# A change to a kernel

A Trainium2 kernel in raw Bass. Each change is traced through the code before it is run; then its result is given, and at the end why.

## The inputs

From the reference program:

~~~python
D_MODEL = 1024
BATCH = 1
SEQ = 256
DEPTH = 4
CHUNK = 64
N_META = 16
QBLOCK = 128
FRONT_PAD = QBLOCK - N_META
N_MIXERS = 3
N_DN_LAYERS = (DEPTH + 2) // 3
N_DA_LAYERS = (DEPTH + 1) // 3
N_LRU_LAYERS = DEPTH // 3
EPS = 1e-6
DN_HEADS = 8
DN_HEAD_K = 128
DN_HEAD_V = 128
DN_QK = DN_HEADS * DN_HEAD_K
DN_V = DN_HEADS * DN_HEAD_V
DN_CONV = 4
DN_CONV_CH = 2 * DN_QK + DN_V
DN_IN = DN_CONV_CH + DN_V + 2 * DN_HEADS
DA_HEADS = 8
DA_HEAD = D_MODEL // (2 * DA_HEADS)
DA_QK = DA_HEADS * 2 * DA_HEAD
DA_V = DA_HEADS * 2 * DA_HEAD
DA_IN = 2 * DA_QK + DA_V
N_BUCKETS = 32
MAX_DISTANCE = 128
NEG_INF = -1e30
LRU_WIDTH = D_MODEL
LRU_BLOCKS = 4
LRU_BLOCK = LRU_WIDTH // LRU_BLOCKS
LRU_CONV = 4
LRU_C = 8.0
D_FF = 4 * D_MODEL
DEPTH_2 = 2
GRID_W = 64
CTX_LEN = 256
N_MOD = 9
D_FF_2 = 2816
RMS_EPS = 1e-6
A_HEADS = 8
A_KV_HEADS = 2
A_HEAD_DIM = 64
WINDOW = 128
BLOCK = WINDOW
ROPE_BASE = 10000.0
B_HEADS = 4
B_DK = 64
B_DV = 128
B_GATE_RANK = 16
B_GATE_NORM = 16.0
def setup_inputs(seed=0):
    out = dict(first_inputs(seed))
    for name, value in second_inputs(seed + 1).items():
        if name != "x":
            out[name + "_2"] = value
    return out
def setup_inputs(seed=0):
    import zlib
    import numpy as np
    out = dict(_drawn_inputs(seed))
    spreads = {}
    factors = {'da_lam_q1': 2.842,
     'da_lam_k1': 4.405,
     'da_lam_q2': 2.797,
     'da_lam_k2': 3.946,
     'lru_conv_b': 4.257,
     'lru_b_rgate': 38.15,
     'lru_b_igate': 8.0,
     'b_mod_2': 4.04,
     'b_a_f_2': 6.511,
     'b_a_b_2': 8.0,
     'sink_2': 23.07,
     'gla_g_2': 7.163,
     'pool_scale_2': 3.338}
    for name, (base, spread) in spreads.items():
        noise = np.random.default_rng([zlib.crc32(name.encode()), seed]).standard_normal(out[name].shape)
        drawn = base * np.exp(spread * noise) if base else spread * noise
        out[name] = jnp.asarray(drawn.astype(out[name].dtype))
    for name, factor in factors.items():
        out[name] = (out[name] * factor).astype(out[name].dtype)
    return out
~~~

## The kernel

This version passes the check below. Parts that the changes do not touch are left out, as marked.

~~~python
from contextlib import ExitStack
import math
import numpy as np
import concourse.bass as bass
from concourse import mybir
F32 = mybir.dt.float32
F32R = mybir.dt.float32r
ALU = mybir.AluOpType
ACT = mybir.ActivationFunctionType
AX = mybir.AxisListType.X
T1 = 272
CHS = [(0, 16), (16, 128), (144, 128)]
RB = 400
# ... lines 14 to 46 left out
def constants():
# ... lines 48 to 76 left out
    b[:, 0, 128:256] = np.where(q <= r, 0.0, -1e30)
    b[:, 1, 0:128] = np.where(q >= r, 0.0, -1e30)
# ... lines 79 to 86 left out
    for g, w in enumerate((2, 4, 8, 16)):
# ... lines 88 to 92 left out
    put("onehot", (np.arange(32)[:, None] == t5_buckets()[None, :]).astype(np.float32))
# ... lines 94 to 143 left out
class Queue:
    def __init__(self, sem, chain):
        self.sem, self.chain, self.n, self.ops, self.seen = sem, chain, 0, [], {}
    def wait(self, *after):
        for t in after:
            if t is None:
                continue
            if isinstance(t, list):
                self.wait(*t)
                continue
            s, v = t
            if self.seen.get(id(s), 0) < v:
                self.seen[id(s)] = v
                self.ops.append(lambda e, s=s, v=v: e.wait_ge(s, v))
    def do(self, fn, *after):
        self.wait(*after)
        if self.chain and self.n:
            self.wait((self.sem, self.n))
        self.n += 1
        self.ops.append(lambda e: fn(e).then_inc(self.sem, 1))
        return self.sem, self.n
    def now(self):
        return (self.sem, self.n) if self.n else None
def build(nc, ins, out):
    with ExitStack() as ctx:
# ... lines 169 to 176 left out
        with nc.sbuf_tensor("UOV", [128, 8192], F32) as uov:
# ... lines 178 to 180 left out
        UOV = uov[:, :]
# ... lines 182 to 184 left out
        HID = sb("HID", 22 * 512)
        SCR = sb("SCR", 12 * 1024)
        CONA = SCR[:, 9216:9216 + NCON[1]]
        CONB = SCR[:, 9216 + NCON[1]:9216 + NCON[1] + NCON[2]]
        SM = sb("SM", 944)
        RBUF = sb("RBUF", 2 * 512)
        TMP = sb("TMP", 4 * 512)
# ... lines 192 to 197 left out
        fscr = nc.dram_tensor("fscr", (8, RB), F32, kind="Internal")
        fscr = fscr.ap()
# ... lines 200 to 202 left out
        s_par, s_x, s_f, s_bias, s_w2, s_ctx, s_con, s_out = (sem(n) for n in ("s_par", "s_x", "s_f", "s_bias", "s_w2", "s_ctx", "s_con", "s_out"))
        V, A, G, M = Queue(s_v, True), Queue(s_a, True), Queue(s_p, True), Queue(s_t, False)
        S = Queue(None, False)
        def dma(dst, src, s, *after):
            S.wait(*after)
            S.ops.append(lambda e: e.dma_start(dst, src).then_inc(s, 16))
        def everyone():
            return [V.now(), A.now(), G.now(), M.now()]
# ... lines 211 to 213 left out
        def con(name, rows=128, a=0, b=None):
            which, o, w = CCOL[name]
            return (CON, CONA, CONB, SCR)[which][0:rows, o + a:o + (w if b is None else b)]
        ident, ones = con("ident"), con("ones")
# ... lines 218 to 220 left out
        def take():
            while bank_free[bank_n[0] % 8] == "out":
                bank_n[0] += 1
            i = bank_n[0] % 8
            bank_n[0] += 1
            f = bank_free[i]
            bank_free[i] = "out"
            return i, PS[:, i, :], f
        def give(i, tok):
            bank_free[i] = tok
        blocks = weight_order()
        wpos = {}
        W_ = {"dma": 0, "split": 0, "used": 0, "pool": 2}
# ... lines 234 to 237 left out
        def pump():
            while W_["dma"] < len(blocks) and (W_["dma"] < RAW or W_["dma"] - RAW in raw_free):
                j = W_["dma"]
                name, k, n, split = blocks[j]
                i = j % RAW
                o = wpos.get(name, 0)
                wpos[name] = o + 128 * k * n
                dma(WR[:, i * 1024:i * 1024 + k * n], ins[name][o:o + 128 * k * n].rearrange("(p w) -> p w", p=128),
                    s_ring[i], raw_free.get(j - RAW))
                raw_tok[j] = (s_ring[i], 16 * (j // RAW + 1))
                W_["dma"] += 1
        def ahead():
            pump()
            while W_["split"] < min(len(blocks), W_["used"] + WS):
                j = W_["split"]
                name, k, n, split = blocks[j]
                if split:
# ... lines 255 to 258 left out
                    ta = act(hi, src, ACT.Copy, raw_tok[j], ws_free.get(j - WS))
                    tb = tt(lo, src, hi.bitcast(F32), ALU.subtract, ta, q=G if j % 4 < W_["pool"] else V)
# ... lines 261 to 270 left out
        def give_raw(j, tok):
            raw_free[j] = tok
            ws_free[j] = ws_free.get(j - WS)
            W_["used"] = j + 1
            pump()
        def gemm(name, K, N, rh, rl, rtok, evac, late=None, each=None, cols=None, lag=1, pool=0):
            W_["pool"] = pool
            kgs = groups(K // 128, 8)
            for m in range(N // 128):
                i, ps, free = take()
                for gi, (k0, k1) in enumerate(kgs):
# ... lines 282 to 286 left out
                    M.wait(ws_tok[j], free if gi == 0 else None)
                    for k in range(k0, k1):
                        M.wait(rtok(k))
# ... lines 290 to 293 left out
                        for p, (w, r) in enumerate(((hi, h), (hi, l), (lo, h))):
                            fn = (lambda e, o=ps[:, 0:n], l=w[:, k - k0, :], r=r, st=k == 0 and p == 0,
                                  sp=k == K // 128 - 1 and p == 2: e.matmul(o, l, r, start=st, stop=sp))
                            if k == k1 - 1 and p == 2:
                                mt = M.do(fn)
                            else:
                                M.ops.append(fn)
# ... lines 301 to 310 left out
        def mms(lst, *after):
            M.wait(*after)
            for n, (o, l, r, st, sp) in enumerate(lst):
                fn = lambda e, o=o, l=l, r=r, st=st, sp=sp: e.matmul(o, l, r, start=st, stop=sp)
                if n == len(lst) - 1:
                    return M.do(fn)
                M.ops.append(fn)
        def transposes(lst, *after):
            M.wait(*after)
            for n, (o, x) in enumerate(lst):
                k = x.shape[0]
                base = 0
                fn = lambda e, o=o, x=x, k=k: e.transpose(o, x, con("ident")[0:k, 0:k])
                if n == len(lst) - 1:
                    return M.do(fn)
                M.ops.append(fn)
        def act(o, i, f, *after, **kw):
            return A.do(lambda e: e.activation(o, i, f, **kw), *after)
        def tt(o, a, b, op, *after, q=None):
            return (q or V).do(lambda e: e.tensor_tensor(o, a, b, op), *after)
        def ts(o, a, s1, s2, op0, op1, *after, q=None):
            if op1 is None:
                return (q or V).do(lambda e: e.tensor_scalar(o, a, s1, None, op0), *after)
            return (q or V).do(lambda e: e.tensor_scalar(o, a, s1, s2, op0, op1), *after)
        def stt(o, a, s, b, op0, op1, *after):
            return V.do(lambda e: e.scalar_tensor_tensor(out=o, in0=a, scalar=s, in1=b, op0=op0, op1=op1), *after)
        def bc(ap, n):
            return ap.unsqueeze(len(ap.shape)).broadcast_to(list(ap.shape) + [n])
        def rev(ap):
            w = ap.shape[1]
            return bass.AP(tensor=ap.tensor, offset=ap.offset + w - 1, ap=[list(ap.ap[0]), [-1, w]])
# ... lines 342 to 345 left out
        def tmp(w):
            i = tmp_n[0] % 4
            tmp_n[0] += 1
            return i, TMP[:, i * 512:i * 512 + w], tmp_free[i]
        rb_n = [0]
        rb_free = [None, None]
        eps_ap = SM[:, 943:944]
        class Norm:
# ... lines 354 to 356 left out
            def add(self, k, src, tok):
                if self.i is None:
                    self.i, ps, free = take()
                    self.ps = ps
                    M.wait(free)
# ... lines 362 to 365 left out
                else:
                    o, l = self.ps[0:16, 0:self.T], con("sel")[:, 15 - k:31 - k]
                self.mt = mms([(o, l, sq, self.n == 0, self.n == self.count - 1)], st)
                tmp_free[ti] = self.mt
                self.n += 1
            def rstd(self, scale):
# ... lines 372 to 378 left out
                return ri, r, V.do(lambda e: e.reciprocal(r, r), t1)
        def spread(r, h, T, *after):
            i, ps, free = take()
            mt = mms([(ps[:, 0:T], ident[0:16, h:h + 1].broadcast_to([16, 128]), r, True, True)], free, *after)
            return i, ps[:, 0:T], mt
        dma(PAR, ins["par"], s_par)
        dma(CON, ins["con"], s_par)
        dma(HB, ins["xt"].rearrange("p (k t) -> p k t", k=8), s_x)
        V.wait(PARS)
        A.wait(PARS)
        G.wait(PARS)
        M.wait(PARS)
        V.do(lambda e: e.memset(eps_ap, 1e-6))
        A.wait(V.now())
# ... lines 393 to 396 left out
        def split_into(pieces):
            out, pend = [], None
            def low(p):
                ti, x, hi, lo, ta, n = p
                tb = tt(lo, x, hi.bitcast(F32), ALU.subtract, ta, q=G if n % 3 == 2 else V)
                tmp_free[ti] = [ta, tb]
                out.append([ta, tb])
            for n, (hi, lo, raw, T, waits) in enumerate(pieces):
                ti, x, tf = tmp(T)
                t = raw(x, tf)
                ta = act(hi, x, ACT.Copy, t, waits)
# ... lines 408 to 423 left out
        def hhook(wname=None, wi=0, second=False):
            nrm[0] = Norm(T1, 8)
            nu.update(toks=[None] * 8, second=second)
            def f(m):
                if wname is not None:
                    w = par(wname, wi + m)
                    hi, lo = UH[:, upos(m, second)], UL[:, upos(m, second)]
                    ta = act(hi, HB[:, m, :], ACT.Copy, htok[m], u_free[0], scale=w)
                    tb = stt(lo, HB[:, m, :], w, hi.bitcast(F32), ALU.mult, ALU.subtract, ta)
                    nu["toks"][m] = [ta, tb]
                nrm[0].add(m, HB[:, m, :], htok[m])
            return f
        def begin():
            ri, r, t = nrm[0].rstd(1.0 / 1024)
            second, toks = nu["second"], nu["toks"]
            rb_busy[0] = ri
            return (lambda k: UH[:, upos(k, second)], lambda k: UL[:, upos(k, second)], lambda k: toks[k], r, t)
        def end():
            rb_free[rb_busy[0]] = V.now()
        rb_busy = [0]
# ... lines 444 to 449 stand in the diff
        AW = SCR[:, 8192:10240].rearrange("p (a n) -> p a n", a=2)
        AC = SCR[:, 10240:12288].rearrange("p (c n) -> p c n", c=2)
        ad = {"dma": 0, "end": 0, "n": 0, "reduce": None, "open": None}
        aw_free = [None, None]
        ac_free = [None, None]
        def adaln_load():
            j = ad["dma"]
            if j >= ad["end"] or j >= ad["n"] + 2:
                return
            o = 131072 * j
            dma(AW[:, j % 2, :], ins["w_mod"][o:o + 131072].rearrange("(p w) -> p w", p=128), s_mod[j % 2],
                aw_free[j % 2], ad["open"])
            ad["dma"] += 1
        def adaln_reduce():
# ... lines 464 to 467 left out
            for c in range(2 if l == 0 and blk < 5 else 1):
                base = 72 * (c if l == 0 else 2) + 8 * blk
                for half in range(2):
                    i, ps, free = take()
# ... lines 472 to 474 left out
                    t = V.do(lambda e, o=dst, i_=ps.rearrange("p (a n) -> p a n", a=4): e.tensor_reduce(o, i_, AX, ALU.add), mt)
# ... lines 476 to 499 left out
        def adaln_during(steps, slabs):
            ad["open"] = everyone()
            ad["end"] += steps
# ... lines 503 to 510 left out
        def mlp(l):
# ... lines 512 to 515 left out
            old = everyone()
            each = adaln_during((24, 16, 16, 16)[l], 60)
            def ev(m, ps, t):
                ti, x, tf = tmp(T1)
                t1 = stt(x, ps[:, 0:T1], 0.0, r, ALU.max, ALU.mult, t, tf, rt)
                pend[m] = (ti, x, t1)
                return t1
            def square(m):
                ti, x, t1 = pend.pop(m)
                act(x, x, ACT.Square, t1)
                t2 = act(HH[:, m, :], x, ACT.Copy, *old)
                t4 = tt(HL[:, m, :], x, HH[:, m, :].bitcast(F32), ALU.subtract, t2, *old, q=G)
# ... lines 528 to 533 stand in the diff
            gemm("mlp_w2", 4096, 1024, lambda k: HH[:, k, :], lambda k: HL[:, k, :], lambda k: ht[k], add_h,
                 late=hhook("norm_mix", 8 * l + 8) if l < 3 else hhook(), each=each, pool=1)
            adaln_reduce()
        def head_norm(O, n, T, pre, wcol, extra, ot):
            N_ = Norm(T, n, rows=True)
            for h in range(n):
                N_.add(h, O(h), ot(h))
            ri, r, t = N_.rstd(1.0 / 128)
            if pre != 1.0:
                t = ts(r, r, pre, None, ALU.mult, None)
            sp = {}
# ... lines 545 to 552 left out
            rb_free[ri] = M.now()
# ... lines 554 to 556 left out
        CV = SCR[:, 11 * 1024:11 * 1024 + 2 * 276].rearrange("p (a t) -> p a t", a=2)
        def conv(ps, t, r, wcol, dst, bias=None, after=()):
# ... lines 559 to 562 left out
            if bias is None:
                t2 = act(dst, c[:, 3:3 + T1], ACT.Copy, t1, *after, scale=wcol(3))
# ... lines 565 to 570 left out
        def clear_cv():
            t = everyone()
            cv_free[0] = cv_free[1] = V.do(lambda e: e.memset(CV[:, :, 0:3], 0.0), *t)
# ... lines 574 to 580 left out
        def deltanet(layer, slot):
            rh, rl, rtok, rr, rt = begin()
            old = everyone()
            X = HID[:, 0:32 * T1].rearrange("p (k t) -> p k t", k=32)
            clear_cv()
            xt = [None] * 32
            BT = SM[:, 32:56].rearrange("p (c h) -> p c h", c=3)
            GT = SM[:, 56:80].rearrange("p (c h) -> p c h", c=3)
            EA = SM[:, 80:88]
            AB = SM[:, 88:112].rearrange("p (c h) -> p c h", c=3)
            BA = SM[0:16, 400:400 + T1]
            st = {}
            def gates(t):
                i, ps, free = take()
                mt = transposes([(ps[0:C, 16 * c:16 * c + 16], BA[:, t0:t0 + C]) for c, (t0, C) in enumerate(CHS)], free, t)
                pv = ps[:, 0:48].rearrange("p (c h) -> p c h", c=3)
                for c, (t0, C) in enumerate(CHS):
                    sg = act(BT[0:C, c, :], pv[0:C, c, 0:8], ACT.Sigmoid, mt)
                for c, (t0, C) in enumerate(CHS):
# ... lines 600 to 602 left out
                for c, (t0, C) in enumerate(CHS):
                    act(AB[0:C, c, :], GT[0:C, c, :], ACT.Abs, t)
                    act(AB[0:C, c, :], AB[0:C, c, :], ACT.Exp, scale=-1.0)
                for c, (t0, C) in enumerate(CHS):
                    t = act(AB[0:C, c, :], AB[0:C, c, :], ACT.Ln, bias=1.0)
                for c, (t0, C) in enumerate(CHS):
# ... lines 609 to 611 left out
            def ev(m, ps, t):
# ... lines 613 to 617 left out
                if m < 24:
                    wc = lambda j: par("dn_conv", slot * 96 + j * 24 + m)
                    t1, xt[m] = conv(ps, t, rr, wc, X[:, m, :], after=old)
                    return t1
                xt[m] = tt(X[:, m, :], ps[:, 0:T1], rr, ALU.mult, t, *old)
                return xt[m]
            l2 = Norm(T1, 16, rows=True)
            def late(m):
# ... lines 626 to 628 left out
                if m >= 0:
                    xt[m] = act(X[:, m, :], X[:, m, :], ACT.Silu, xt[m])
                if 0 <= m < 16:
                    l2.add(m, X[:, m, :], xt[m])
                if m == 16:
                    st["l2"] = l2.rstd(1.0)
                if 16 <= m < 32:
                    ri, r, t = st["l2"]
                    j = m - 16
                    i, ps, mt = spread(r, j, T1, t)
                    if j < 8:
                        xt[j] = stt(X[:, j, :], X[:, j, :], 128.0 ** -0.5, ps, ALU.mult, ALU.mult, mt)
                    else:
                        xt[j] = tt(X[:, j, :], X[:, j, :], ps, ALU.mult, mt)
                    give(i, xt[j])
                    rb_free[ri] = mt
            gemm("dn_w_in", 1024, 4224, rh, rl, rtok, ev, late=late, lag=2, pool=4)
            end()
# ... lines 647 to 664 stand in the diff
                        i, ps, free = take()
                        M.wait(free)
                        lst = [x for h in range(4 * half, 4 * half + 4) for x in items(h, ps[:, (h % 4) * 128:(h % 4) * 128 + 128])]
                        res.append((i, ps.rearrange("p (h c) -> p h c", h=4), mms(lst, *after)))
                    return res
                def pairT(items, *after):
                    res = []
                    for half in range(2):
                        i, ps, free = take()
                        M.wait(free)
                        lst = [items(h, ps[:, (h % 4) * 128:(h % 4) * 128 + 128]) for h in range(4 * half, 4 * half + 4)]
                        res.append((i, ps.rearrange("p (h c) -> p h c", h=4), transposes(lst, *after)))
                    return res
                hs = [slice(0, 4), slice(4, 8)]
                i, ps, free = take()
                M.wait(free)
                g = GT[0:C, c, :]
                mt = mms([(ps[0:C, 0:8], con("incl")[0:C, 0:C], g, True, True)], gt)
                t = V.do(lambda e, o=gcc, i_=ps[0:C, 0:8]: e.tensor_copy(o, i_), mt)
                give(i, t)
                gcct = t
                te = act(egc, gcc, ACT.Exp, t)
                bet = tt(be, BT[0:C, c, :], egc, ALU.mult, te)
                gb = pair(lambda h, o: [(o[:, 0:C], GT[0:C, c, h:h + 1].broadcast_to([C, 128]), con("incl")[0:C, 0:C], True, True)])
                for n, (i, ps, mt) in enumerate(gb):
                    t1 = act(EB[:, hs[n], 0:C], ps[:, :, 0:C], ACT.Exp, mt)
                    t = tt(DTI[0:C, hs[n], 0:C], ps[0:C, :, 0:C], bc(gcc[:, hs[n]], C), ALU.subtract, mt, gcct, t1)
                    t = tt(kd[:, hs[n]], ps[0:C, :, C - 1], gcc[:, hs[n]], ALU.subtract)
                    give(i, [t1, t])
                ebt = t1
                kdt = act(kd, kd, ACT.Exp, t)
# ... lines 696 to 731 stand in the diff
                t = tt(DT[0:C, :, 0:C], bcm(ident[0:C, 0:C], 8), DT[0:C, :, 0:C], ALU.subtract)
                offs, t1s = [OFF, OFG], [T1B, T1C]
                off_free = [None, None]
                def blk(x, s, odd):
                    return x[0:C, :, 0:C].rearrange("p h (b two s) -> p h b two s", two=2, s=s)[:, :, :, odd, :]
                def b3(ps, s, odd):
                    return blk(ps.rearrange("p (h c) -> p h c", h=4), s, odd)
                def off(s, z):
                    tz = G.do(lambda e, o=blk(t1s[z], s, 1): e.memset(o, 0.0), off_free[z])
                    to = tt(offs[z][0:C, :, 0:C], AT[0:C, :, 0:C], bcm(con(f"mt{s}")[0:C, 0:C], 8), ALU.mult, t1, off_free[z], q=G)
                    return [tz, to]
                s, z = 2, 0
# ... lines 744 to 749 stand in the diff
                    T1_ = t1s[z]
                    for n in range(2):
                        i, ps, free = take()
                        mt = mms([(ps[0:C, (h % 4) * 128:(h % 4) * 128 + C], offs[z][0:C, h, 0:C], DD[0:C, h, 0:C], True, True)
                                  for h in range(4 * n, 4 * n + 4)], free, ot, td[n])
                        tm.append(act(blk(T1_, s, 0)[:, hs[n]], b3(ps, s, 0), ACT.Copy, mt))
                        give(i, tm[-1])
                    for n in range(2):
                        i2, ps2, free = take()
                        m2 = mms([(ps2[0:C, (h % 4) * 128:(h % 4) * 128 + C], T1_[0:C, h, 0:C], DT[0:C, h, 0:C], True, True)
                                  for h in range(4 * n, 4 * n + 4)], free, tm[n])
                        if not last:
                            i1, ps1, free = take()
                            m1 = mms([(ps1[0:C, (h % 4) * 128:(h % 4) * 128 + C], DT[0:C, h, 0:C], T1_[0:C, h, 0:C], True, True)
                                      for h in range(4 * n, 4 * n + 4)], free)
                            t = tt(blk(DD, s, 0)[:, hs[n]], blk(DD, s, 0)[:, hs[n]], b3(ps1, s, 0), ALU.subtract, m1)
                            give(i1, t)
                            m2 = m1
                        t = tt(blk(DT, s, 1)[:, hs[n]], blk(DT, s, 1)[:, hs[n]], b3(ps2, s, 1), ALU.subtract, m2)
                        give(i2, t)
# ... lines 770 to 775 stand in the diff
                        nwt = ts(NW[:, hs[n], 0:C], ps[:, :, 0:C], -1.0, None, ALU.mult, None, mt)
                        give(i, nwt)
                    pv_ = pair(lambda h, o: [(o[0:C, :], DT[0:C, h, 0:C], VB[0:C, h, :], True, False),
# ... lines 779 to 797 stand in the diff
                            t = tt(ST[:, hs[n], :], ST[:, hs[n], :], ps, ALU.add, mt)
                            give(i, t)
                    else:
# ... lines 801 to 811 stand in the diff
                 late=hhook("norm_mlp", 8 * layer, True))
            u_free[0] = [M.now()]
        def diffattn(layer):
            rh, rl, rtok, rr, rt = begin()
            X = HID[:, 0:24 * T1].rearrange("p (k t) -> p k t", k=24)
            O = HID[:, 24 * T1:32 * T1].rearrange("p (k t) -> p k t", k=8)
# ... lines 818 to 839 stand in the diff
                    for t0, C in CHS:
                        xt[m] = stt(rev(X[:, m, t0:t0 + C]), ps[:, t0:t0 + C], 0.125, rr[:, t0:t0 + C], ALU.mult, ALU.mult, t, rt)
                else:
                    xt[m] = tt(X[:, m, :], ps[:, 0:T1], rr, ALU.mult, t)
                return xt[m]
# ... lines 845 to 850 stand in the diff
            t = tt(LP[:, 1:2], par("lam", 2), par("lam", 3), ALU.mult)
            i, ps, free = take()
            mt = mms([(ps[:, 0:2], ones, LP, True, True)], free, t)
            LE = SM[:, 114:116]
            t = act(LE, ps[:, 0:2], ACT.Exp, mt)
            give(i, t)
            NLAM = SM[:, 116:117]
            t = tt(NLAM, LE[:, 1:2], LE[:, 0:1], ALU.subtract, t)
            lamt = ts(NLAM, NLAM, -LAMBDA_INIT, None, ALU.add, None)
            VT = SCR[:, 3500:3500 + 3072].rearrange("p (c h e) -> p c h e", c=3, h=8)
            for c, (t0, C) in enumerate(CHS):
                for half in range(2):
                    i, ps, free = take()
                    mt = transposes([(ps[0:C, 128 * a:128 * a + 128], X[:, 16 + 4 * half + a, t0:t0 + C]) for a in range(4)],
                                    free, *xt[16:24])
                    vt = act(VT[0:C, c, 4 * half:4 * half + 4, :], ps[0:C].rearrange("p (h e) -> p h e", h=4), ACT.Copy, mt)
                    give(i, vt)
            PB = SCR[:, 6600:6600 + 5 * 2 * 272].rearrange("p (s a k) -> p s a k", s=5, a=2)
            PT = SCR[:, 9400:9400 + 3 * 384].rearrange("p (s c q) -> p s c q", s=3, c=3)
            ST = SM[:, 160:160 + 20].rearrange("p (s a) -> p s a", s=5)
# ... lines 871 to 875 left out
            def scores(n, h, c):
                t0, C = CHS[c]
                w, z = W[c], n % NB
                for a in range(2):
                    i, ps, free = take()
                    p0 = 64 * a
                    mt = mms([(ps[0:C, 0:w], X[p0:p0 + 64, h, t0:t0 + C], X[p0:p0 + 64, 8 + h, 0:w], True, True)],
                             free, *xt[0:16])
                    P = PB[0:C, z, a, 0:w]
                    t = tt(P, ps[0:C, 0:w], BI[0:C, h, WO[c]:WO[c] + w], ALU.add, mt, bit, pb_free[z])
                    give(i, t)
                mx = ST[0:C, z, 0:2]
                ts_[n] = V.do(lambda e, o=mx, i_=PB[0:C, z, :, 0:w]: e.tensor_reduce(o, i_, AX, ALU.max, negate=True))
            def exp(n, h, c):
                C = CHS[c][1]
                w, z = W[c], n % NB
                for a in range(2):
                    P = PB[0:C, z, a, 0:w]
                    exps[n] = act(P, P, ACT.Exp, ts_[n], bias=ST[0:C, z, a:a + 1], accum_out=ST[0:C, z, 2 + a:3 + a])
            def combine(n, h, c):
                t0, C = CHS[c]
                w, z = W[c], n % NB
                sm = ST[0:C, z, 2:4]
                V.do(lambda e, o=sm: e.reciprocal(o, o), exps[n])
# ... lines 900 to 903 left out
            def turn(n, h, c):
                t0, C = CHS[c]
                w, z, y = W[c], n % NB, n % 3
                i, ps, free = take()
                kc = [(k0, kn) for k0, kn in CHS if k0 < w]
                mt = transposes([(ps[0:kn, 128 * j:128 * j + C], PB[0:C, z, 0, k0:k0 + kn]) for j, (k0, kn) in enumerate(kc)],
                                free, ts_[n])
                pb_free[z] = mt
                t = act(PT[0:16, y, 0, 0:C], ps[0:16, 0:C], ACT.Copy, mt, pt_free[y])
                if len(kc) > 1:
                    t = act(PT[:, y, 1:len(kc), 0:C], ps[:, 128:128 * len(kc)].rearrange("p (c q) -> p c q", q=128)[:, :, 0:C],
                            ACT.Copy, mt)
                give(i, t)
                ptk[n] = t
            def values(n, h, c):
                t0, C = CHS[c]
                w, y = W[c], n % 3
                kc = [(k0, kn) for k0, kn in CHS if k0 < w]
                i, ps, free = take()
                mt = mms([(ps[:, 0:C], VT[0:kn, j, h, :], PT[0:kn, y, j, 0:C], j == 0, j == len(kc) - 1)
                          for j, (k0, kn) in enumerate(kc)], free, ptk[n], vt)
                pt_free[y] = mt
                ot[h] = V.do(lambda e, o=rev(O[:, h, t0:t0 + C]), i_=ps[:, 0:C]: e.tensor_copy(o, i_), mt)
# ... lines 927 to 931 left out
            u_free[0] = [M.now()]
        def rglru(layer):
            rh, rl, rtok, rr, rt = begin()
            X = HID[:, 0:32 * T1].rearrange("p (k t) -> p k t", k=32)
            SS = SCR[:, 0:16 * T1].rearrange("p (k t) -> p k t", k=16)
            UHv, ULv = uview(T1)
            old = everyone()
            V.wait(*old)
            A.wait(*old)
            clear_cv()
            xt = [None] * 16
            def ev(m, ps, t):
                if m < 8:
                    t1 = tt(X[:, m, :], ps[:, 0:T1], rr, ALU.mult, t, rt)
                    xt[m] = act(X[:, m, :], X[:, m, :], ACT.Gelu_apprx_tanh, t1)
                    return t1
                wc = lambda j: par("lru_conv", j * 8 + m - 8)
                t1, xt[m] = conv(ps, t, rr, wc, X[:, m, :], bias=par("lru_conv_b", m - 8))
                return t1
            gemm("lru_w_in", 1024, 2048, rh, rl, rtok, ev, pool=2)
            end()
            u_free[0] = [M.now()]
            gt = [None] * 16
            for gi, (name, bname) in enumerate((("lru_w_r", "lru_b_r"), ("lru_w_i", "lru_b_i"))):
                for half in range(2):
                    si, w, tok = raw_block(name)
                    for b in range(2):
                        blk = 2 * half + b
                        for m in range(2):
                            i, ps, free = take()
                            mt = mms([(ps[:, 0:T1], w[:, 2 * b + k, 128 * m:128 * m + 128], X[:, 8 + 2 * blk + k, :], k == 0, k == 1)
                                      for k in range(2)], free, tok, *xt[8:16])
# ... lines 964 to 967 left out
            L, L2 = SM[:, 200:208], SM[:, 208:216]
# ... lines 969 to 986 left out
            def raw(x, tf, k):
# ... lines 988 to 991 left out
                V.do(lambda e, o=o, a=SS[:, k, :], b=r: e.tensor_tensor_scan(o, a, b, 0.0, ALU.mult, ALU.add))
# ... lines 993 to 996 left out
            u_free[0] = [M.now()]
# ... lines 998 to 1010 left out
        dma(XC[:, :, 0:256], ins["ctxt"].rearrange("p (k t) -> p k t", k=8), s_ctx, *everyone())
        MV = MD[:, 0:152].rearrange("p (n k) -> p n k", k=8)
        def mods(which, l, ss):
# ... lines 1014 to 1022 left out
            A.wait(V.now())
# ... lines 1024 to 1028 left out
        def modulate(s, wx, wc, uf, whole=None):
# ... lines 1030 to 1032 left out
            def raw(x, tf, k):
                parts = ((wx, T - 256),) + (((wc, 0),) if wc is not None else ())
                for which, c0 in parts:
                    cx = 256 if which == wx else 0
                    stt(x[:, c0:c0 + 256], XC[:, k, cx:cx + 256], MV[:, 6 * which + s, k:k + 1], r[:, c0:c0 + 256],
                        ALU.mult, ALU.mult, t, tf)
                t1 = V.now()
                for which, c0 in parts:
                    o = 72 * which + 24 * s + k
                    t2 = act(x[:, c0:c0 + 256], x[:, c0:c0 + 256], ACT.Identity, t1, bias=MOD[:, o:o + 1])
# ... lines 1043 to 1048 left out
        def swiglu(s, wx, wc, wi, wo, Tn, steps=0):
# ... lines 1050 to 1053 left out
            old = everyone()
# ... lines 1055 to 1066 left out
            def late(m):
# ... lines 1068 to 1071 left out
                t3 = act(HH[:, k, :], x, ACT.Copy, t2, *old)
                t4 = tt(HL[:, k, :], x, HH[:, k, :].bitcast(F32), ALU.subtract, t3, *old, q=G)
# ... lines 1074 to 1076 left out
            u_free[0] = [M.now()]
# ... lines 1078 to 1085 left out
        def mixer():
            ut, _, H_, L_ = modulate(1, 0, 1, u_free[0])
            old = everyone()
            V.wait(*old)
            A.wait(*old)
            G.wait(*old)
            dma(CONA, ins["cona"], s_con, *old)
            dma(CONB, ins["conb"], s_con)
            X = HID[:, 0:19 * 512].rearrange("p (k t) -> p k t", k=19)
            xt = [None] * 19
            W2 = SM[0:32, 400:912]
            t = V.do(lambda e: e.memset(W2, 0.0))
            dma(W2[0:16, 0:256], ins["w_a2_f"], s_w2, t)
            dma(W2[16:32, 256:512], ins["w_a2_b"], s_w2)
            V.wait((s_con, 32))
            LAW, GCW = SCR[:, 1024:3072], SCR[:, 3072:5120]
            LA = LAW.rearrange("p (d k t) -> p d k t", d=2, k=2)
            GC = GCW.rearrange("p (d k t) -> p d k t", d=2, k=2)
            QT = SCR[:, 5120:6144].rearrange("p (d k t) -> p d k t", d=2, k=2)
            KT = SCR[:, 6144:7168].rearrange("p (d k t) -> p d k t", d=2, k=2)
            DC = SM[:, 240:272].rearrange("p (d k c) -> p d k c", d=2, k=2)
            g_ = {}
            def ev(n, ps, t):
                m = ORDER[n]
                if 14 <= m < 18:
                    xt[m] = act(X[:, m, 0:256], ps[:, 0:256], ACT.Silu, t)
                elif m in (0, 1, 2, 3, 6, 7):
                    xt[m] = act(X[:, m, 0:256], ps[:, 0:256], ACT.Copy, t, scale=0.125)
                else:
                    r = 32 if m == 18 else 128
                    act(X[0:r, m, 0:256], ps[0:r, 256:512], ACT.Copy, t)
                    xt[m] = act(X[0:r, m, 256:512], ps[0:r, 0:256], ACT.Copy, t)
                return xt[m]
            def late(n):
                if n == 0:
                    for d in range(2):
                        for k in range(2):
                            i, ps, free = take()
                            mt = mms([(ps, W2[:, 256 * d + 128 * k:256 * d + 128 * k + 128], X[0:32, 18, :], True, True)], free, (s_w2, 32), xt[18])
# ... lines 1125 to 1134 left out
                if n == 4:
                    for k in range(2):
                        for d in range(2):
                            o_, i_ = (rev(GC[:, d, k, :]), rev(LA[:, d, k, :])) if d else (GC[:, d, k, :], LA[:, d, k, :])
                            g_["g"] = V.do(lambda e, o=o_, i_=i_: e.tensor_tensor_scan(o, con("reset"), i_, 0.0, ALU.mult, ALU.add))
                if n == 5:
                    for d in range(2):
# ... lines 1142 to 1144 left out
                        for k in range(2):
                            tt(LA[:, d, k, :].rearrange("p (c t) -> p c t", c=8), bc(g4[:, k, :, e0], 64), g4[:, k, :, :], ALU.subtract)
# ... lines 1147 to 1149 left out
                if n == 6:
                    g_["e"] = act(LAW, LAW, ACT.Exp, g_["d"])
                    for d in range(2):
                        tt(QT[:, d], QT[:, d], X[:, 6:8, 0:256], ALU.mult, g_["q"], xt[6], xt[7])
                        tt(KT[:, d], KT[:, d], X[:, 8:10, 0:256], ALU.mult, xt[8], xt[9])
# ... lines 1155 to 1160 left out
            u_free[0] = [M.now()]
            dct = qt = ket = [A.now(), V.now()]
            M.wait((s_con, 32))
            for m in (0, 1, 2, 3, 4):
                i, ps, free = take()
                mt = mms([(ps[:, 0:256], con("perm"), X[:, m, 0:256], True, True)], free, xt[m])
                ti, x, tf = tmp(256)
                tt(x, ps[:, 0:256], con("sin"), ALU.mult, mt, tf)
                give(i, V.now())
                tt(X[:, m, 0:256], X[:, m, 0:256], con("cos"), ALU.mult)
                xt[m] = tt(X[:, m, 0:256], X[:, m, 0:256], x, ALU.add)
                tmp_free[ti] = xt[m]
            K2 = SCR[:, 0:512]
            i, ps, free = take()
            mt = mms([(ps, con("swap"), X[:, 4, :], True, True)], free, xt[4])
            k2t = act(K2, ps, ACT.Copy, mt)
            give(i, k2t)
            VA = SCR[:, 512:1024].rearrange("p (c e) -> p c e", c=4)
            i, ps, free = take()
            mt = transposes([(ps[:, 128 * c:128 * c + 128], X[:, 5, 128 * c:128 * c + 128]) for c in range(4)], free, xt[5])
            vat = act(VA, ps.rearrange("p (c e) -> p c e", c=4), ACT.Copy, mt)
            give(i, vat)
            PB = UOV[:, 4096:6656].rearrange("p (s k) -> p s k", s=5)
            PT = UOV[:, 6656:8192].rearrange("p (s k) -> p s k", s=3)
            ST = SM[:, 220:240].rearrange("p (s a) -> p s a", s=5)
            O = UOV[:, 2048:4096].rearrange("p (k t) -> p k t", k=8)
# ... lines 1187 to 1190 left out
            def scores(n, h, qb):
# ... lines 1192 to 1194 left out
                i, ps, free = take()
                mt = mms([(ps, X[p0:p0 + 64, h // 2, 128 * qb:128 * qb + 128], kk, True, True)], free, xt[0:5], k2t)
                P = PB[:, z, :]
                t = tt(P, ps, con("band", 128, 512 * qb, 512 * qb + 512), ALU.add, mt, pb_free[z])
                give(i, t)
                mx = ST[:, z, 0:1]
                V.do(lambda e, o=mx, i_=P: e.tensor_reduce(o, i_, AX, ALU.max))
                ts_[n] = ts(mx, mx, par("sink", h), -1.0, ALU.max, ALU.mult)
            def exp(n, h, qb):
                z = n % 5
                P = PB[:, z, :]
                mx, sm, es = (ST[:, z, a:a + 1] for a in range(3))
                act(P, P, ACT.Exp, ts_[n], bias=mx, accum_out=sm)
                exps[n] = act(es, par("sink", h), ACT.Exp, bias=mx)
            def combine(n, h, qb):
                z = n % 5
                P = PB[:, z, :]
                sm, es = ST[:, z, 1:2], ST[:, z, 2:3]
                tt(sm, sm, es, ALU.add, exps[n])
                V.do(lambda e, o=sm: e.reciprocal(o, o))
                ts_[n] = ts(P, P, sm, None, ALU.mult, None)
            def turn(n, h, qb):
                z, y = n % 5, n % 3
                P = PB[:, z, :]
                i, ps, free = take()
                mt = transposes([(ps[:, 128 * c:128 * c + 128], P[:, 128 * c:128 * c + 128]) for c in range(4)], free, ts_[n])
                pb_free[z] = mt
                ptk[n] = act(PT[:, y, :], ps, ACT.Copy, mt, pt_free[y])
                give(i, ptk[n])
            def values(n, h, qb):
                y = n % 3
                p0, g = 64 * (h % 2), h // 4
                i, ps, free = take()
                mt = mms([(ps[p0:p0 + 64, 0:128], VA[:, c, 64 * g:64 * g + 64], PT[:, y, 128 * c:128 * c + 128], c == 0, c == 3)
# ... lines 1229 to 1231 left out
                ot[h // 2] = V.do(lambda e, o=o, i_=ps[p0:p0 + 64, 0:128]: e.tensor_copy(o, i_), mt, *u_free[0])
                give(i, ot[h // 2])
            VT = SCR[:, 7168:9216].rearrange("p (b v) -> p b v", b=4)
            SS = [GCW.rearrange("p (c v) -> p c v", c=4), UOV[:, 0:2048].rearrange("p (c v) -> p c v", c=4)]
            SC = HID[:, 9728:10752].rearrange("p (d v) -> p d v", d=2)
            vts, ketk = [None] * 4, {}
            S_ = {}
            def values_turned(b):
                i, ps, free = take()
                mt = transposes([(ps[:, 128 * h:128 * h + 128], X[:, 10 + h, 128 * b:128 * b + 128]) for h in range(4)], free, xt[10:14])
                vts[b] = act(VT[:, b, :], ps, ACT.Copy, mt)
                give(i, vts[b])
            def keys_turned(d, b):
                i, ps, free = take()
                mt = transposes([(ps[:, 128 * k:128 * k + 128], LA[:, d, k, 128 * b:128 * b + 128]) for k in range(2)], free, ket)
                ketk[d, b] = act(LA[:, d, :, 128 * b:128 * b + 128], ps[:, 0:256].rearrange("p (k t) -> p k t", k=2), ACT.Copy, mt)
                give(i, ketk[d, b])
            def state(step, d):
# ... lines 1250 to 1282 left out
            A.wait(*old2)
            V.wait(*old2)
            M.wait(*old2)
# ... lines 1286 to 1328 left out
        def pool():
            old = everyone()
            V.wait(*old)
            A.wait(*old)
# ... lines 1333 to 1464 left out
def kernel(**inputs):
# ... lines 1466 to 1469 left out
    arrays, ins = {}, {}
    for name, v in laid.items():
        v = np.ascontiguousarray(v)
        arrays[f"in_{name}"] = v
        ins[name] = nc.dram_tensor(f"in_{name}", v.shape, mybir.dt.from_np(v.dtype), kind="ExternalInput").ap()
# ... lines 1475 to 1479 left out
~~~

## The check

Each version is built for the chip and then run in the instruction-level simulator with its race detector on. The run must end, and the outputs must be finite and agree with the reference within bounds. A version can fail by a data race, a semaphore race, a deadlock, NaN or inf, wrong values, a read of memory that it has not written, or a refusal by the build. The simulator fills memory that was never written with NaN and refuses most reads of bytes that still belong to an earlier tile.

## Change 1, to the kernel above

~~~diff
--- before.py
+++ after.py
@@ -444,6 +444,15 @@
         f = hhook("norm_mix", 0)
         for k in range(8):
             f(k)
+        RBT = SM[0:32, 16:24]
+        dma(RBT, ins["rel_bias"], s_bias)
+        FS = SM[0:8, 300:300 + RB]
+        def bias_table():
+            i, ps, free = take()
+            mt = mms([(ps[0:8, 0:RB], RBT, con("onehot", 32), True, True)], free, (s_bias, 16))
+            t = act(FS, ps[0:8, 0:RB], ACT.Copy, mt)
+            give(i, t)
+            dma(fscr, FS, s_f, t)
         CS = SM[:, 0:16].rearrange("p (k c) -> p k c", k=8)
         act(CS[:, :, 0], par("c", 0, 8), ACT.Silu)
         cst = act(CS[:, :, 1], par("c_ctx", 0, 8), ACT.Silu)
@@ -528,6 +537,8 @@
                 tmp_free[ti] = t4
                 ht[m] = [t2, t4]
             pend = {}
+            if l == 0:
+                bias_table()
             gemm("mlp_w1", 1024, 4096, rh, rl, rtok, ev, late=square, each=each, pool=1)
             end()
             u_free[0] = [M.now()]
@@ -647,18 +658,31 @@
             u_free[0] = [M.now()]
             gt = st["gt"]
             old = everyone()
-            R = [UOV[:, 1024 * n:1024 * n + 1024] for n in range(8)] + [SCR[:, 1024 * n:1024 * n + 1024] for n in range(10)]
+            R = [UOV[:, 1024 * n:1024 * n + 1024] for n in range(8)] + [SCR[:, 1024 * n:1024 * n + 1024] for n in range(11)] \
+                + [HID[:, 8704 + 1024 * n:9728 + 1024 * n] for n in range(2)]
             h3 = lambda x: x.rearrange("p (h c) -> p h c", h=8)
-            EB, DTI, T1B, OFF, AM, AT, DD, DT, KBG, KD, VB, AQ, NW, QG, ST, VN, OFG, T1C = [h3(x) for x in R]
-            SMC = SM[:, 128:128 + 48].rearrange("p (a h) -> p a h", a=6)
+            R = [h3(x) for x in R]
+            small = [h3(TMP[:, 128 * n:128 * n + 128]) for n in range(12)]
+            NW, VN, ST = R[0], R[1], R[2]
+            names = ("EB", "DTI", "T1B", "T1C", "OFF", "OFG", "AM", "AT", "DD", "DT", "KBG", "KD", "VB", "AQ", "QG")
+            b1 = dict(zip(names, R[3:18]))
+            b2 = dict(EB=b1["T1B"], QG=b1["T1C"], KBG=b1["OFF"], KD=b1["OFG"], VB=b1["AM"], AQ=b1["AT"], AM=b1["DD"],
+                      AT=R[18], DTI=b1["DTI"], DD=b1["EB"], DT=b1["QG"], T1B=b1["KBG"], T1C=b1["KD"], OFF=b1["VB"],
+                      OFG=b1["AQ"])
+            b0 = dict(zip(names[:10], small), AQ=small[10], KBG=None, QG=None, KD=R[18], VB=R[19], VN=R[20])
+            SMC = SM[:, 704:704 + 96].rearrange("p (c a h) -> p c a h", c=3, a=4)
             V.wait(*old)
             A.wait(*old)
-            for c, (t0, C) in enumerate(CHS):
+            oTs = [None] * 3
+            def chunk(c, B):
+                t0, C = CHS[c]
+                EB, DTI, T1B, T1C, OFF, OFG, AM, AT, DD, DT, KBG, KD, VB, AQ, QG = (B[n] for n in names)
+                VN_ = B.get("VN", VN)
                 sl = slice(t0, t0 + C)
                 Q = lambda h: X[:, h, sl]
                 Kk = lambda h: X[:, 8 + h, sl]
                 Vv = lambda h: X[:, 16 + h, sl]
-                gcc, egc, be, kd = (SMC[0:C, a, :] for a in range(4))
+                gcc, egc, be, kd = (SMC[0:C, c, a, :] for a in range(4))
                 def pair(items, *after):
                     res = []
                     for half in range(2):
@@ -696,36 +720,44 @@
                 t = ts(DTI[0:C, :, 0:C], DTI[0:C, :, 0:C], 0.0, None, ALU.min, None)
                 t = act(DTI[0:C, :, 0:C], DTI[0:C, :, 0:C], ACT.Exp, t)
                 dtit = tt(DTI[0:C, :, 0:C], DTI[0:C, :, 0:C], bcm(con("incl")[0:C, 0:C], 8), ALU.mult, t)
-                qgt = tt(QG[:, :, 0:C], X[:, 0:8, sl], EB[:, :, 0:C], ALU.mult, ebt, *xt[0:8], q=G)
+                qgt = tt(QG[:, :, 0:C], X[:, 0:8, sl], EB[:, :, 0:C], ALU.mult, ebt, *xt[0:8], q=G) if c > 0 else None
+                yield
                 kt = pairT(lambda h, o: (o[0:C, :], Kk(h)), *xt[8:16])
                 for n, (i, ps, mt) in enumerate(kt):
-                    t = tt(KBG[0:C, hs[n], :], ps[0:C], bc(be[:, hs[n]], 128), ALU.mult, mt, bet)
-                    t = tt(KD[0:C, hs[n], :], ps[0:C], bc(kd[:, hs[n]], 128), ALU.mult, kdt)
+                    if c > 0:
+                        tt(KBG[0:C, hs[n], :], ps[0:C], bc(be[:, hs[n]], 128), ALU.mult, mt, bet)
+                    t = tt(KD[0:C, hs[n], :], ps[0:C], bc(kd[:, hs[n]], 128), ALU.mult, mt, kdt)
                     give(i, t)
                 kbt = t
+                yield
                 vt = pairT(lambda h, o: (o[0:C, :], Vv(h)), *xt[16:24])
                 for n, (i, ps, mt) in enumerate(vt):
                     t = tt(VB[0:C, hs[n], :], ps[0:C], bc(BT[0:C, c, hs[n]], 128), ALU.mult, mt)
                     give(i, t)
                 vbt = t
+                yield
                 qk = pair(lambda h, o: [(o[0:C, 0:C], Kk(h), Q(h), True, True)], *xt[0:8])
                 for n, (i, ps, mt) in enumerate(qk):
                     t = tt(AQ[0:C, hs[n], 0:C], ps[0:C, :, 0:C], DTI[0:C, hs[n], 0:C], ALU.mult, mt)
                     give(i, t)
                 aqt = t
+                yield
                 t = tt(DTI[0:C, :, 0:C], DTI[0:C, :, 0:C], bcm(con("strict")[0:C, 0:C], 8), ALU.mult)
                 kk = pair(lambda h, o: [(o[0:C, 0:C], Kk(h), Kk(h), True, True)])
                 for n, (i, ps, mt) in enumerate(kk):
                     t = tt(DTI[0:C, hs[n], 0:C], ps[0:C, :, 0:C], DTI[0:C, hs[n], 0:C], ALU.mult, mt)
                     give(i, t)
+                yield
                 sT = pairT(lambda h, o: (o[0:C, 0:C], DTI[0:C, h, 0:C]), t)
                 for n, (i, ps, mt) in enumerate(sT):
                     t = tt(AM[0:C, hs[n], 0:C], ps[0:C, :, 0:C], bc(BT[0:C, c, hs[n]], C), ALU.mult, mt)
                     give(i, t)
+                yield
                 aT = pairT(lambda h, o: (o[0:C, 0:C], AM[0:C, h, 0:C]), t)
                 for n, (i, ps, mt) in enumerate(aT):
                     t1 = act(AT[0:C, hs[n], 0:C], ps[0:C, :, 0:C], ACT.Copy, mt)
                     give(i, t1)
+                yield "inverse"
                 t = tt(DD[0:C, :, 0:C], AM[0:C, :, 0:C], bcm(con("mlow")[0:C, 0:C], 8), ALU.mult)
                 t = tt(DD[0:C, :, 0:C], bcm(ident[0:C, 0:C], 8), DD[0:C, :, 0:C], ALU.subtract)
                 t = tt(DT[0:C, :, 0:C], AT[0:C, :, 0:C], bcm(con("mt1")[0:C, 0:C], 8), ALU.mult, t1)
@@ -744,6 +776,7 @@
                 ot = off(2, 0)
                 td = [t, t]
                 while s < C:
+                    yield
                     last = 2 * s >= C
                     nxt = None if last else off(2 * s, 1 - z)
                     tm = []
@@ -770,6 +803,7 @@
                         td[n] = t
                     off_free[z] = m2
                     s, z, ot = 2 * s, 1 - z, nxt
+                yield "state"
                 if c > 0:
                     pw = pair(lambda h, o: [(o[:, 0:C], KBG[0:C, h, :], DT[0:C, h, 0:C], True, True)], t, kbt)
                     for n, (i, ps, mt) in enumerate(pw):
@@ -779,19 +813,22 @@
                                              (o[0:C, :], NW[:, h, 0:C], ST[:, h, :], False, True)], nwt, vbt)
                 else:
                     pv_ = pair(lambda h, o: [(o[0:C, :], DT[0:C, h, 0:C], VB[0:C, h, :], True, True)], t, vbt)
+                yield
                 for n, (i, ps, mt) in enumerate(pv_):
-                    vnt = act(VN[0:C, hs[n], :], ps[0:C], ACT.Copy, mt)
+                    vnt = act(VN_[0:C, hs[n], :], ps[0:C], ACT.Copy, mt)
                     give(i, vnt)
+                yield
                 if c > 0:
                     po = pair(lambda h, o: [(o[:, 0:C], ST[:, h, :], QG[:, h, 0:C], True, False),
-                                            (o[:, 0:C], VN[0:C, h, :], AQ[0:C, h, 0:C], False, True)], vnt, aqt, qgt)
+                                            (o[:, 0:C], VN_[0:C, h, :], AQ[0:C, h, 0:C], False, True)], vnt, aqt, qgt)
                 else:
-                    po = pair(lambda h, o: [(o[:, 0:C], VN[0:C, h, :], AQ[0:C, h, 0:C], True, True)], vnt, aqt)
+                    po = pair(lambda h, o: [(o[:, 0:C], VN_[0:C, h, :], AQ[0:C, h, 0:C], True, True)], vnt, aqt)
                 for n, (i, ps, mt) in enumerate(po):
-                    oT = act(X[:, hs[n], sl], ps[:, :, 0:C], ACT.Copy, mt, qgt)
+                    oTs[c] = oT = act(X[:, hs[n], sl], ps[:, :, 0:C], ACT.Copy, mt, qgt)
                     give(i, oT)
+                yield
                 if c < 2:
-                    pS = pair(lambda h, o: [(o, KD[0:C, h, :], VN[0:C, h, :], True, True)])
+                    pS = pair(lambda h, o: [(o, KD[0:C, h, :], VN_[0:C, h, :], True, True)])
                     if c > 0:
                         t = tt(ST, ST, EB[:, :, C - 1].unsqueeze(2).broadcast_to([128, 8, 128]), ALU.mult, po[1][2])
                         for n, (i, ps, mt) in enumerate(pS):
@@ -801,11 +838,27 @@
                         for n, (i, ps, mt) in enumerate(pS):
                             t = V.do(lambda e, o=ST[:, hs[n], :], i_=ps: e.tensor_copy(o, i_), mt)
                             give(i, t)
-                allt = everyone()
-                V.wait(*allt)
-                A.wait(*allt)
-                G.wait(*allt)
-                M.wait(*allt)
+            def until(g, mark):
+                for m in g:
+                    yield
+                    if m == mark:
+                        return
+            def together(*gs):
+                gs = list(gs)
+                while gs:
+                    gs = [g for g in gs if next(g, "end") != "end"]
+            def barrier():
+                t = everyone()
+                for q in (V, A, G, M):
+                    q.wait(*t)
+            c0, c1, c2 = chunk(0, b0), chunk(1, b1), chunk(2, b2)
+            together(until(c0, None), until(c1, "state"))
+            barrier()
+            together(until(c1, None), until(c2, "inverse"))
+            barrier()
+            together(c2)
+            barrier()
+            oT = oTs
             UHv, ULv = uview(T1)
             toks = head_norm(lambda h: X[:, h, :], 8, T1, 1.0, par("dn_norm", slot), lambda h: X[:, 24 + h, :], lambda h: oT)
             gemm("dn_w_out", 1024, 1024, lambda k: UHv[:, k, :], lambda k: ULv[:, k, :], lambda k: toks[k], add_h,
@@ -818,22 +871,12 @@
             old = everyone()
             V.wait(*old)
             A.wait(*old)
-            RBT = SM[0:32, 16:24]
-            dma(RBT, ins["rel_bias"], s_bias)
-            i, ps, free = take()
-            mt = mms([(ps[0:8, 0:RB], RBT, con("onehot", 32), True, True)], free, (s_bias, 16))
-            FS = SCR[0:8, 11 * 1024:11 * 1024 + RB]
-            t = act(FS, ps[0:8, 0:RB], ACT.Copy, mt)
-            give(i, t)
-            dma(fscr, FS, s_f, t)
             BI = SCR[:, 0:8 * 432].rearrange("p (h k) -> p h k", h=8)
             W = [16, 144, 272]
             WO = [0, 16, 160]
             for c, (t0, C) in enumerate(CHS):
                 src = bass.AP(tensor=fscr.tensor, offset=fscr.offset + 272 - t0 - C, ap=[[1, C], [RB, 8], [1, W[c]]])
                 dma(BI[0:C, :, WO[c]:WO[c] + W[c]], src, s_f, (s_f, 16), *old)
-            V.do(lambda e: e.memset(BI[64:128, :, 16 + 80:16 + 144], -1e30), (s_f, 64))
-            bit = V.do(lambda e: e.memset(BI[64:128, :, 160 + 208:160 + 272], -1e30))
             xt = [None] * 24
             def ev(m, ps, t):
                 if m < 8:
@@ -845,6 +888,8 @@
             UHv, ULv = uview(T1)
             gemm("da_w_in", 1024, 3072, rh, rl, rtok, ev)
             end()
+            V.do(lambda e: e.memset(BI[64:128, :, 16 + 80:16 + 144], -1e30), (s_f, 64))
+            bit = V.do(lambda e: e.memset(BI[64:128, :, 160 + 208:160 + 272], -1e30))
             u_free[0] = [M.now()]
             LP = SM[:, 112:114]
             tt(LP[:, 0:1], par("lam", 0), par("lam", 1), ALU.mult)
~~~

### Trace

1. Hunks in order.
- Setup: adds `RBT` = SM 16:24, a DMA on `s_bias`, and `FS` = SM rows 0:8, columns 300:700. `bias_table()` does one matmul, one copy and one DMA to `fscr` on `s_f`.
- mlp: calls `bias_table()` at l == 0.
- deltanet buffers: `R` grows to 21 slots of 1024 columns (8 in UOV, 11 in SCR, 2 in HID). `small` is cut from TMP, with per-chunk maps b0, b1, b2, and SMC moves to SM 704:800.
- deltanet body: the loop becomes a generator `chunk(c, B)` with plain `yield`s and the marks `"inverse"` and `"state"`.
- Tail: the per-chunk all-engine wait goes. `until`, `together` and `barrier` arrive, and `oT = oTs`.
- diffattn: the table computation is removed, and the two -1e30 memsets move behind the gemm.

2. Extents. SCR is 12288 columns and R[18] ends at 11264. R[19] and R[20] are HID 8704:10752; X ends at 32*272 = 8704 and HID has 11264 columns. TMP has 2048 columns and `small` uses 12*128 = 1536. SMC ends at 800, below `eps_ap` at 943, and BA (400:672) lies under 704. All fit.

3. Does `RBT` collide with `CS`? `CS` is 0:16 and `RBT` is 16:24, so they are disjoint. `FS` 300:700 overlaps BA 400:672. BA is used in layer 0 before the mlp, and the chained A queue's `act(FS...)` follows its matmul. For the later reuse in layer 3, diffattn's bias DMAs wait `(s_f, 16)` and the vector memset waits `(s_f, 64)`, so the outgoing read of `FS` has ended. Whatever the left-out lines keep in SM 300:700 cannot be seen.

4. `s_f` arithmetic: one table DMA gives 16 and three loads give 48, 64 in all. The S queue waits 16 before the three are issued, so 64 means everything has landed. The moved memsets still carry `(s_f, 64)` and still precede the `scores` that wait on `bit`.

5. Do b1 and b2 collide while c1 is in its state part? After `"state"`, c1 uses EB R3, DT R12, KBG R13, KD R14, VB R15, AQ R16, QG R17 and R0 to R2. Up to `"inverse"`, c2 writes R4, R5, R6, R7, R8, R9, R10, R11 and R18. These are disjoint. c2's later DD = R3 and DT = R17 come behind `barrier()`. The maps are sound provided the generators run as far as the driver seems to mean.

6. Do they run that far? The driver is `for m in g: yield; if m == mark: return`. A bare `yield` in `chunk` delivers m = None. For `until(c0, None)` the mark is also None.
- Round 1: c0 runs to its first bare `yield`, right after `qgt = ... if c > 0 else None`; m = None and `until` yields.
- Round 2: `None == None` is true, so `until` returns and `next(g, "end")` gives "end". c0 is dropped from the list.
Nothing later resumes c0. Its key, value, inverse, VN, output and `pS` parts are never emitted.

7. `until(c1, "state")`: bare yields give None, which differs from "state", and "inverse" differs too. It therefore runs through all inverse trips (s = 2, 4, ..., 64 for C = 128) and stops at `"state"`. That part is complete.

8. After the first barrier comes `until(c1, None)`. c1 resumes and emits `pw`, `NW` and the `pv_` pair, which reads `ST[:, h, :]`, then reaches the bare `yield`. On the next round None equals None and it ends. c1 never writes VN, its X outputs or its ST update, and the two banks taken for `pv_` are never given back. `take()` skips "out" banks, so 6 remain after layer 0 and 4 after layer 3's deltanet. Whether later sections need more cannot be settled from the printed lines.

9. `until(c2, "inverse")` stops correctly and `together(c2)` runs c2 to its end, since None and "state" both differ from "end". c2 writes VN itself before reading it. It also reads ST in `pv_` and in `po`.

10. Who writes ST? Its only writers are `e.tensor_copy(o, i_)` into `ST[:, hs[n], :]` in c0's last segment and the two `tt(ST...)` updates in c1's last segment. By steps 6 and 8 neither segment is emitted. ST is R[2] = UOV 2048:3072. What lies there in layer 0?

11. The preceding writers of UOV are the hook's `UH[:, upos(m, second)]` and `UL[...]` with second False, 8*272 = 2176 columns each. Two sets of hi and lo for `second` would need 8704 columns against 8192. The T = 512 program needs UH and UL of 4096 columns each. That points to UH at 0:4096 and UL at 4096:8192, so the first set fills 0:2176 and 4096:6272. The definitions are left out, so this is an inference. Under it, UOV 2176:3072 has not been written when layer 0's matmuls read ST, so the simulator's NaN fill enters `pv_` and `po`. With a packed layout, the same read would give stale finite activations.

12. Does NaN reach the result? c2's `po` sums `ST` times QG into X for columns 144:272, then head_norm, `dn_w_out` and the residual HB take it. It would spread through every later layer. Columns 0:144 of X keep the q values instead of the outputs, so the result is wrong even without NaN.

13. Does `oT = oTs` with None entries break the build? `Queue.wait` recurses into lists and skips None, so the build goes on. No race arises from the abandoned parts, because `barrier()` covers every compute queue (V, A, G and M), M's `pv_` included.

14. Weighing: the None mark truncates c0 and c1 on every schedule, and the state ST is read without ever being produced. The first visible effect should be NaN from the unwritten part of ST in layer 0. Plain wrong values is the alternative if the hidden layout had filled those bytes. A hang through leaked banks would come earlier, in the `while` loop of `take()` as the kernel is traced, and only with all eight banks "out". The forecast is failure by NaN.

Verdict before the run: it produces NaN or inf (chance of passing: 3 in 100).

### Result

The version read memory that it had not written, or went out of bounds.

~~~text
RuntimeError: Attempt to read data for sbuf tensor UOV (id: 9) accessed memory that's potentially conflicting with
  - UH (line 179, 
~~~

## Trying a fix

Steps 6, 8 and 10 found this: `ST`, UOV columns 2048:3072, is read unwritten. The cut message names UOV (id 9) against UH (line 179), likely those stale bytes. Both `None` calls must instead run their chunks to exhaustion; passing the generators directly leaves `until` for real marks.

~~~diff
--- before.py
+++ after.py
@@ -853,7 +853,7 @@
                     q.wait(*t)
             c0, c1, c2 = chunk(0, b0), chunk(1, b1), chunk(2, b2)
-            together(until(c0, None), until(c1, "state"))
+            together(c0, until(c1, "state"))
             barrier()
-            together(until(c1, None), until(c2, "inverse"))
+            together(c1, until(c2, "inverse"))
             barrier()
             together(c2)
~~~

No mark a chunk yields equals "end", so c0 now writes ST before the first barrier and c1 updates it before the second, while c2 stays on disjoint slots. Newly emitted work is the risk: c0 uses TMP and HID 8704:10752, and two `pv_` banks stay held across a yield, which leaves six. G's first memset into TMP follows c1's `qgt`, so it is ordered. Left-out SM users remain a smaller doubt. Chance of passing: 87 in 100.

The patched version passed the check.

The pass confirms that c0 and c1 run to their ends in this schedule; it does not show which instruction made the refused read, and the patched version was not run on a chip. The patch cures the fault and gives up nothing: c1's state part still overlaps c2 up to "inverse", and no barrier was added. The remaining `until` calls name real marks. The doubt about SM users rested on left-out lines, and the word "likely" on the cut message as well.

## Why change 1 failed

The rule comes from the code: `until` tests `if m == mark`, and a bare `yield` hands it None, so None cannot stand for "run to the end". A generator that no later call resumes emits nothing more, however many barriers follow. Before the change the loop body had no `yield`: each chunk's part was emitted whole, with `ST` written at c = 0 before c = 1 read it.

The ownership check is the simulator's, and nothing in the printed code makes one on a chip. A chip would multiply leftover bytes as state, leave the outputs of the first two chunks out of X, and give wrong results (not run).

The trace in hindsight. The predicted symptom, NaN, was wrong; the cause was right. Steps 6, 8 and 10 decided it.

Step 11: "the same read would give stale finite activations" is false here; the simulator refuses a read through UOV of bytes that conflict with UH. Its own inferred layout puts UH at 0:2176, which overlaps ST at 2048:2176, so the conflict was within reach.

Step 14: "The first visible effect should be NaN" is false; the refused read came first. For the same reason step 11's "the simulator's NaN fill enters `pv_` and `po`" and the spread of NaN in step 12 did not happen in this run. Step 14's "Plain wrong values is the alternative" is false too, since it leaves out the refused read.

Step 11's layout rested on left-out lines; the message confirms only that UH and UOV share memory. The two banks leaked per deltanet in step 8 are not leaked in the patched version, where c1 runs on to its `give`.

To carry over. When a loop body becomes a generator driven by marks, compare each mark with what a bare `yield` delivers and follow the generator to its last segment. Then check that every buffer a later stage reads still has an emitted write under its own tensor name, because the simulator refused an aliased read before any NaN was reported.
